# A change to a kernel

A Trainium2 kernel in Tile. Each change is traced through the code before it is run; then its result is given, and at the end why.

## The inputs

From the reference program:

~~~python
D_MODEL = 2048
BATCH = 1
SEQ = 256
DEPTH = 1
DEC_BATCH = 8
DEC_SEQ = 8
PAST_LEN = 2048
PAGE_SIZE = 128
N_HEADS = 4
D_QK = 256
D_V = 512
D_MLSTM = N_HEADS * D_V
D_CONV = D_MODEL
CONV_W = 31
D_FF = 5632
CHUNK = 128
LN_EPS = 1e-5
ALPHA = (2.0 * DEPTH) ** 0.25
BETA = (8.0 * DEPTH) ** -0.25
_SIZES = (N_HEADS * D_QK, N_HEADS * D_QK, D_MLSTM, D_MLSTM, N_HEADS, N_HEADS,
          D_CONV, D_CONV, D_MODEL, D_MODEL)
D_IN = int(sum(_SIZES))
SPLIT_IDX = [int(s) for s in np.cumsum(_SIZES)[:-1]]
kernel_name = "hybrid_mlstm_conformer_decoder_step"
_first_inputs = setup_inputs
_narrow_inputs = setup_inputs
~~~

The reference program's inputs, by name, type and shape:

~~~text
x_prompt: float32 [1, 256, 2048]
x_sample: float32 [8, 8, 2048]
state_C: float32 [1, 8, 4, 256, 512]
state_n: float32 [1, 8, 4, 256]
state_m: float32 [1, 8, 4]
cache_conv: float32 [1, 8, 30, 2048]
ffn1_w1: float32 [1, 2048, 5632]
ffn1_w3: float32 [1, 2048, 5632]
ffn1_w2: float32 [1, 5632, 2048]
ln1_g: float32 [1, 2048]
ln1_b: float32 [1, 2048]
w_in: float32 [1, 2048, 14344]
b_igate: float32 [1, 4]
b_fgate: float32 [1, 4]
mh_norm_g: float32 [1, 2048]
conv_w: float32 [1, 31, 2048]
conv_b: float32 [1, 2048]
conv_ln_g: float32 [1, 2048]
conv_ln_b: float32 [1, 2048]
w_out: float32 [1, 2048, 2048]
ln2_g: float32 [1, 2048]
ln2_b: float32 [1, 2048]
ffn2_w1: float32 [1, 2048, 5632]
ffn2_w3: float32 [1, 2048, 5632]
ffn2_w2: float32 [1, 5632, 2048]
ln3_g: float32 [1, 2048]
ln3_b: float32 [1, 2048]
~~~

## The kernel

This version passes the check below.

~~~python
import collections
import functools
import numpy as np
import concourse.bass as bass
import concourse.tile as tile
from concourse import mybir
F32 = mybir.dt.float32
F32R = mybir.dt.float32r
AF = mybir.ActivationFunctionType
ALU = mybir.AluOpType
P = 128
D = 2048
KD = D // P
DFF = 5632
KF = DFF // P
SEQ = 256
NB = 8
NS = 8
TS = NB * NS
T = SEQ + TS
H = 4
DQK = 256
DV = 512
CW = 31
HIST = CW - 1
EPS = 1e-5
ALPHA = 2.0 ** 0.25
NQ = 4
QH = KF // NQ
CB = 8
PB = 4
SEGW = HIST + NS
Q0, K0, V0, O0, A0, G0, GA0, GB0 = 0, 8, 16, 32, 48, 64, 80, 96
GATE_COL = 2 * H * DQK + 2 * H * DV
def w_in_schedule():
    def qkv(h):
        return ([("q", 2 * h + j) for j in range(2)] + [("k", 2 * h + j) for j in range(2)]
                + [("v", 4 * h + j) for j in range(4)])
    def oga(h):
        return [x for j in range(4) for x in (("o", 4 * h + j), ("ga", 4 * h + j))]
    others = qkv(0) + qkv(1) + oga(0) + qkv(2) + oga(1) + qkv(3)
    groups = [[("a", 0), ("g", 0), ("a", 1), ("g", 1)]]
    steps = range(2, KD)
    done = 0
    for n, i in enumerate(steps):
        groups += [[("a", i)], [("g", i)]]
        upto = len(others) * (n + 1) // len(steps)
        groups += [[x] for x in others[done:upto]]
        done = upto
    tail = oga(2) + [("gb", j) for j in range(KD)] + oga(3)
    return groups + [[x] for x in tail]
W_IN_BASE = {"q": Q0, "k": K0, "v": V0, "o": O0, "a": A0, "g": G0, "ga": GA0, "gb": GB0}
def ffn_schedule():
    out = []
    for q in range(NQ):
        f0 = q * QH
        rest = list(range(f0, f0 + QH))
        if q == 0:
            out.append(("up", q, rest[:2]))
            rest = rest[2:]
        out += [("up", q, [f]) for f in rest]
        out += [("down", q, [m]) for m in range(KD)]
    return out
def w_out_schedule():
    return [[0, 1, 2, 3]] + [[m] for m in range(4, KD)]
def block_order():
    order = []
    def ffn(n):
        for kind, q, ms in ffn_schedule():
            if kind == "up":
                order.extend((f"ffn{n}_w{j}", k, m) for k in range(KD) for m in ms for j in (1, 3))
            else:
                order.extend((f"ffn{n}_w2", k, m) for m in ms for k in range(q * QH, (q + 1) * QH))
    ffn(1)
    for group in w_in_schedule():
        order.extend(("w_in", k, W_IN_BASE[x] + i) for k in range(KD) for x, i in group)
    for ms in w_out_schedule():
        order.extend(("w_out", k, m) for k in range(KD) for m in ms)
    ffn(2)
    return order
PARAMS = ["ln1_g", "ln1_b", "conv_b", "conv_ln_g", "conv_ln_b", "mh_norm_g", "ln2_g", "ln2_b", "ln3_g", "ln3_b"]
ROWS = 32 + H
R_M, R_K, R_E, R_W, R_N = 0, T, 2 * T, 3 * T, 1024
C_ID, C_TRI, C_BTRI, C_PICK, C_GATE, C_SEL = 0, 128, 256, 320, 352, 360
C_N = C_SEL + H * P
class Stream:
    AHEAD = 3
    RAW_AHEAD = 3
    def __init__(self, nc, pool, src, n_blocks):
        self.nc, self.pool, self.src = nc, pool, src
        self.n_chunks, self.n_parts = n_blocks // CB, n_blocks // PB
        self.raw, self.parts = {}, {}
        self.next_raw = self.next_split = 0
        self.i = 0
    def load(self, pieces=1):
        c = self.next_raw
        self.next_raw += 1
        t = self.pool.tile([P, CB * P], F32, tag="wraw", name="wraw", bufs=4)
        n = CB * P // pieces
        for i in range(pieces):
            s = slice(i * n, (i + 1) * n)
            self.nc.sync.dma_start(out=t[:, s], in_=self.src[c][:, s])
            yield
        self.raw[c] = t
    def _split(self, p):
        nc = self.nc
        c, j = divmod(p, CB // PB)
        raw = self.raw[c][:, j * PB * P:(j + 1) * PB * P]
        if (j + 1) * PB == CB:
            del self.raw[c]
        hi = self.pool.tile([P, PB * P], F32R, tag="whi", name="whi", bufs=5)
        lo = self.pool.tile([P, PB * P], F32R, tag="wlo", name="wlo", bufs=5)
        nc.scalar.activation(hi, raw, AF.Copy)
        nc.vector.tensor_tensor(out=lo, in0=raw, in1=hi.bitcast(F32), op=ALU.subtract)
        self.parts[p] = (hi, lo)
    def advance(self, p):
        while self.next_raw < min(p // (CB // PB) + self.RAW_AHEAD + 1, self.n_chunks):
            for _ in self.load():
                pass
        while self.next_split < min(p + self.AHEAD + 1, self.n_parts):
            self._split(self.next_split)
            self.next_split += 1
    def get(self):
        p, j = divmod(self.i, PB)
        if j == 0:
            self.parts.pop(p - 1, None)
            self.advance(p)
        self.i += 1
        hi, lo = self.parts[p]
        s = slice(j * P, (j + 1) * P)
        return hi[:, s], lo[:, s]
class Kernel:
    TICK = 4
    def __init__(self, tc, a):
        self.tc, self.nc, self.a = tc, tc.nc, a
        self.lanes = [collections.deque() for _ in range(4)]
        self.blocks = 0
    def later(self, gen, lane=0):
        self.lanes[lane].append(gen)
    def step(self, lane):
        if lane:
            try:
                next(lane[0])
            except StopIteration:
                lane.popleft()
    def tick(self):
        for lane in self.lanes:
            self.step(lane)
    def drain(self, lanes, done):
        while not done():
            assert any(self.lanes[i] for i in lanes)
            for i in lanes:
                self.step(self.lanes[i])
    def t(self, name, dtype=F32, shape=None):
        return self.tp.tile(shape or [P, T], dtype, tag="t", name=name)
    def acc(self, n=T):
        return self.ps.tile([P, n], F32, tag="acc", name="acc", bufs=5)
    def sm(self, shape, name):
        return self.ps.tile(shape, F32, tag="sm", name=name, bufs=3)
    def mm3(self, ps, block, xh, xl, first, last):
        hi, lo = block
        mm = self.nc.tensor.matmul
        mm(ps, hi, xh, start=first, stop=False)
        mm(ps, hi, xl, start=False, stop=False)
        mm(ps, lo, xh, start=False, stop=last)
    def gemm(self, accs, xs):
        n = len(xs)
        for k, (xh, xl) in enumerate(xs):
            for ps in accs:
                self.mm3(ps, self.stream.get(), xh, xl, k == 0, k == n - 1)
                self.blocks += 1
                if self.blocks % self.TICK == 0:
                    self.tick()
    def col(self, name, k):
        i = PARAMS.index(name) * KD + k
        return self.par[:, i:i + 1]
    def scol(self, name, factor, k):
        return self.scaled[name, factor][:, k:k + 1]
    def rsqrt(self, r, v):
        nc = self.nc
        t = self.t("rsq")
        nc.scalar.activation(t, v, AF.Ln)
        nc.scalar.activation(r, t, AF.Exp, scale=-0.5)
        nc.scalar.activation(t, r, AF.Square)
        nc.vector.tensor_tensor(out=t, in0=t, in1=v, op=ALU.mult)
        return nc.vector.scalar_tensor_tensor(out=r, in0=t, scalar=-3.0, in1=r, op0=ALU.add, op1=ALU.mult)
    def tanh_half(self, x, bias=None):
        t = self.t("th")
        self.nc.scalar.activation(t, x, AF.Tanh, scale=0.5, **({} if bias is None else {"bias": bias}))
        return t
    def sigmoid(self, x, bias=None):
        t = self.tanh_half(x, bias)
        self.nc.vector.tensor_scalar(t, t, 0.5, 0.5, op0=ALU.mult, op1=ALU.add)
        return t
    def preload_log(self):
        self.tc.keep_in_program_order(self.nc.scalar.preload_act_table_set("natural_log_exp_and_others"))
    def split(self, x, names=("xh", "xl")):
        nc = self.nc
        hi, lo = self.t(names[0], F32R), self.t(names[1], F32R)
        nc.scalar.activation(hi, x, AF.Copy)
        nc.vector.tensor_tensor(out=lo, in0=x, in1=hi.bitcast(F32), op=ALU.subtract)
        return hi, lo
    def total(self, ps, n, x, start=True, stop=True):
        for i, part in enumerate(self.split(x)):
            self.nc.tensor.matmul(ps, self.one_r[n], part, start=start and i == 0, stop=stop and i == 1)
    def ahead(self, j, z, name):
        nc = self.nc
        hi, lo = (self.t(x, F32R, [P, T + 2]) for x in ("eh", "el"))
        g = self.col(name + "_g", j)
        nc.scalar.activation(hi[:, :T], z, AF.Copy, scale=g)
        nc.vector.scalar_tensor_tensor(out=lo[:, :T], in0=z, scalar=g, in1=hi[:, :T].bitcast(F32), op0=ALU.mult, op1=ALU.subtract)
        for x, src in zip((hi, lo), self.gb[name]):
            nc.vector.tensor_copy(x[:, T:], src[:, j, :].bitcast(F32))
        return hi, lo
    def normed(self, ps, norm):
        nc = self.nc
        w = self.mp.tile([P, 2], F32, tag="w2", name="w2", bufs=4)
        nc.vector.tensor_copy(w, ps[:, T:])
        t = self.t("late")
        nc.vector.tensor_tensor(out=t, in0=ps[:, :T], in1=norm.r, op=ALU.mult)
        nc.vector.scalar_tensor_tensor(out=t, in0=norm.mr, scalar=w[:, 0:1], in1=t, op0=ALU.mult, op1=ALU.subtract)
        nc.scalar.activation(t, t, AF.Identity, scale=0.5, bias=w[:, 1:2])
        return t
    def first_group(self, count, norm, name):
        accs = [self.acc(T + 2) for _ in range(count)]
        ys = []
        def tiles():
            for k in range(KD):
                ys.append(self.affine_split(*norm.scaled(k, name)))
                norm.z[k] = None
                yield
        self.later(tiles(), 1)
        self.gemm(accs, norm.early)
        self.drain((1,), lambda: len(ys) == KD)
        norm.early.clear()
        return [self.normed(ps, norm) for ps in accs], ys
    def joined(self, x, name):
        t = self.t(name)
        hi, lo = x
        self.nc.gpsimd.tensor_tensor(out=t, in0=hi.bitcast(F32), in1=lo.bitcast(F32), op=ALU.add)
        return t
    def build(self):
        tc, nc, a = self.tc, self.nc, self.a
        with (
            tc.tile_pool(name="const", bufs=1) as cp,
            tc.tile_pool(name="w", bufs=2) as wp,
            tc.tile_pool(name="t", bufs=72) as tp,
            tc.tile_pool(name="m", bufs=2) as mp,
            tc.tile_pool(name="ps", bufs=2, space=bass.MemoryType.PSUM) as ps,
        ):
            self.tp, self.mp, self.ps = tp, mp, ps
            st = self.stream = Stream(nc, wp, a["wst"], len(block_order()))
            xs = []
            def x(n):
                k = len(xs)
                n = min(n, KD - k)
                raw = mp.tile([P, n * T], F32, tag="c0", name="xraw", bufs=3)
                nc.sync.dma_start(out=raw, in_=a["xT"][:, k * T:(k + n) * T])
                xs.extend(self.split(raw[:, i * T:(i + 1) * T]) for i in range(n))
            x(1)
            for _ in st.load(CB // PB):
                x(1)
            while len(xs) < KD:
                if st.next_raw <= st.RAW_AHEAD:
                    for _ in st.load():
                        pass
                x(2 if len(xs) < 7 else 3)
            self.consts(cp)
            norm = self.ffn(1, xs)
            mix, ys = self.mixer(norm)
            norm = self.out_proj(mix, ys)
            self.last_norm(self.ffn(2, None, norm))
    def consts(self, cp):
        nc, a = self.nc, self.a
        cst = cp.tile([P, C_N], F32, name="cst")
        nc.sync.dma_start(out=cst, in_=a["cst"])
        self.ident = cst[:, C_ID:C_ID + P]
        self.tri = cst[:, C_TRI:C_TRI + P]
        self.btri = cst[:TS, C_BTRI:C_BTRI + TS]
        self.pick = cst[:, C_PICK:C_PICK + NB // 2 * NS]
        self.pick_g = cst[:4 * H, C_GATE:C_GATE + 2 * H]
        self.par = cp.tile([P, len(PARAMS) * KD], F32, name="par")
        nc.sync.dma_start(out=self.par, in_=a["par"])
        self.cw = cp.tile([P, KD, CW], F32, name="cw")
        nc.sync.dma_start(out=self.cw, in_=a["cw"])
        self.wg = cp.tile([P, KD, 2 * H], F32, name="wg")
        nc.sync.dma_start(out=self.wg, in_=a["wg"])
        self.gbias = cp.tile([P, 2 * H], F32, name="gbias")
        nc.sync.dma_start(out=self.gbias, in_=a["gbias"].partition_broadcast(P))
        self.n0 = cp.tile([P, H, 2, NB], F32, name="n0")
        nc.sync.dma_start(out=self.n0, in_=a["n0"])
        self.m0 = cp.tile([H, NB], F32, name="m0")
        nc.sync.dma_start(out=self.m0, in_=a["m0"])
        self.nn = cp.tile([P, H, 2, 1 + NB], F32, name="nn")
        self.ones = cp.tile([P, P], F32, name="ones")
        nc.vector.memset(self.ones, 1.0)
        self.mean_d = cp.tile([P, P], F32, name="mean_d")
        nc.vector.memset(self.mean_d, 1.0 / D)
        self.minus_mean = cp.tile([P, P], F32, name="minus_mean")
        nc.vector.memset(self.minus_mean, -1.0 / D)
        self.one_r = {}
        for n in (1, D, D // 2, DV):
            self.one_r[n] = cp.tile([P, P], F32R, name=f"one_{n}")
            nc.vector.tensor_scalar(self.one_r[n], self.ones, 1.0 / n, None, op0=ALU.mult)
        self.gb = {}
        for n in ("ln1", "ln2"):
            i = PARAMS.index(n + "_g")
            src = self.par[:, i * KD:(i + 2) * KD].rearrange("p (c k) -> p k c", c=2)
            hi, lo = (cp.tile([P, KD, 2], F32R, name=f"{n}_{x}") for x in ("hi", "lo"))
            nc.scalar.activation(hi, src, AF.Copy)
            nc.vector.tensor_tensor(out=lo, in0=src, in1=hi.bitcast(F32), op=ALU.subtract)
            self.gb[n] = hi, lo
        self.scaled = {}
        for f, names in (-0.5, [n for n in PARAMS if n.endswith("_g")]), (-0.125, ["mh_norm_g"]), (0.5, ["conv_ln_b"]):
            for n in names:
                if (n, f) not in self.scaled and not (n == "mh_norm_g" and f == -0.5):
                    t = cp.tile([P, KD], F32, name=f"{n}_scaled")
                    i = PARAMS.index(n) * KD
                    nc.vector.tensor_scalar(t, self.par[:, i:i + KD], f, None, op0=ALU.mult)
                    self.scaled[n, f] = t
        self.ident_r = cp.tile([P, P], F32R, name="ident_r")
        nc.vector.tensor_copy(self.ident_r, self.ident)
        self.sel = cp.tile([ROWS, H * P], F32R, name="sel")
        nc.vector.tensor_copy(self.sel, cst[:ROWS, C_SEL:C_SEL + H * P])
    def ffn(self, n, xs, norm=None):
        nc = self.nc
        z = [None] * KD
        hs = {}
        new = Norm(self, z, EPS / ALPHA ** 2, "ln1" if n == 1 else None, KD)
        for kind, q, ms in ffn_schedule():
            if kind == "up":
                if xs is None:
                    accs, xs = self.first_group(2 * len(ms), norm, "ln2")
                else:
                    accs = [self.acc() for _ in range(2 * len(ms))]
                    self.gemm(accs, xs)
                for j, f in enumerate(ms):
                    s = self.t("s")
                    nc.scalar.activation(s, accs[2 * j], AF.Silu)
                    hh = self.t("h")
                    nc.vector.tensor_tensor(out=hh, in0=s, in1=accs[2 * j + 1], op=ALU.mult)
                    hs[f] = self.split(hh, ("hh", "hl"))
                    if f == KF - 1:
                        self.preload_log()
                continue
            m, = ms
            if q == 0:
                z[m] = self.joined(xs[m], "z")
            ps = self.acc()
            self.gemm([ps], [hs[f] for f in range(q * QH, (q + 1) * QH)])
            nc.vector.scalar_tensor_tensor(out=z[m], in0=ps, scalar=0.5 / ALPHA, in1=z[m], op0=ALU.mult, op1=ALU.add)
            if q == NQ - 1:
                if m == 0:
                    xs.clear()
                new.add(m)
            if m == KD - 1:
                for f in range(q * QH, (q + 1) * QH):
                    del hs[f]
        new.finish()
        return new
    def last_norm(self, norm):
        nc = self.nc
        by_pe, by_pool = (0, 4, 8, 12), (3, 7, 11, 15)
        z, d = norm.z, {}
        def centre(k):
            eng = nc.gpsimd if k in by_pool else nc.vector
            eng.tensor_tensor(out=z[k], in0=z[k], in1=norm.mean, op=ALU.subtract)
            d[k] = z[k]
        with self.tc.issue_after(norm.sums.ins):
            for k in by_pe:
                d[k] = self.acc()
                nc.tensor.matmul(d[k], self.ident, z[k], start=True, stop=False)
                nc.tensor.matmul(d[k], self.minus_mean, norm.s, start=False, stop=True)
        for k in (3, 7, 1):
            centre(k)
        with self.tc.issue_after(norm.var.ins):
            for k in (2, 5, 6, 9, 11, 15):
                centre(k)
        first = None
        for k in list(d) + [k for k in range(KD) if k not in d]:
            with self.tc.issue_after((norm.last if k in d else first).ins):
                if k not in d:
                    centre(k)
                eng = nc.gpsimd if k in by_pool else nc.vector
                mul = eng.tensor_tensor(out=z[k], in0=d[k], in1=norm.r, op=ALU.mult)
                if eng is nc.vector and first is None:
                    first = mul
                g, b = self.scol("ln3_g", -0.5, k), self.col("ln3_b", k)
                if k % 3 == 1:
                    nc.vector.tensor_scalar(z[k], z[k], g, b, op0=ALU.mult, op1=ALU.add)
                else:
                    nc.scalar.activation(z[k], z[k], AF.Identity, scale=g, bias=b)
                nc.sync.dma_start(out=self.a["yT"][k], in_=z[k])
    def affine_split(self, u, b):
        nc = self.nc
        hi, lo = self.t("xh", F32R), self.t("xl", F32R)
        nc.scalar.activation(hi, u, AF.Identity, bias=b)
        nc.vector.scalar_tensor_tensor(out=lo, in0=u, scalar=b, in1=hi.bitcast(F32), op0=ALU.add, op1=ALU.subtract)
        return hi, lo
    def gates_product(self, ys):
        nc, mp = self.nc, self.mp
        w = mp.tile([P, KD, 2, 2 * H], F32R, tag="wgp", name="wgp", bufs=1)
        nc.scalar.activation(w[:, :, 0, :], self.wg, AF.Copy)
        nc.vector.tensor_tensor(out=w[:, :, 1, :], in0=self.wg, in1=w[:, :, 0, :].bitcast(F32), op=ALU.subtract)
        g8 = self.acc()[:4 * H, :]
        for k, parts in enumerate(ys):
            for i, x in enumerate(parts):
                nc.tensor.matmul(g8, w[:, k].rearrange("p i h -> p (i h)"), x, start=k + i == 0, stop=k == KD - 1 and i == 1)
        self.later(self.gates(g8))
    def gates(self, g8):
        nc, mp = self.nc, self.mp
        mm = nc.tensor.matmul
        row = lambda name: self.t(name)[:H, :]
        grow = self.t("grow")[:4 * H, :]
        nc.scalar.activation(grow, g8, AF.Copy)
        yield
        tp = self.sm([P, 3, 2 * H], "gt")
        for i, n in enumerate((P, P, TS)):
            mm(tp[:n, i, :], grow[:, i * P:i * P + n], self.pick_g, start=True, stop=True)
        gt = mp.tile([P, 3, 2 * H], F32, tag="gt", name="gt", bufs=1)
        nc.vector.memset(gt, 0.0)
        gb = self.gbias.unsqueeze(1).to_broadcast([P, 3, 2 * H])
        for sl in (np.s_[:, 0:2, :], np.s_[:TS, 2:3, :]):
            nc.vector.tensor_tensor(out=gt[sl], in0=tp[sl], in1=gb[sl], op=ALU.add)
        ig, fg = gt[:, :, 0:H], gt[:, :, H:2 * H]
        sp = mp.tile([P, 3, H], F32, tag="sp", name="sp", bufs=1)
        nc.scalar.activation(sp, fg, AF.Abs)
        nc.scalar.activation(sp, sp, AF.Exp, scale=-1.0)
        nc.scalar.activation(sp, sp, AF.Ln, bias=1.0)
        lf = mp.tile([P, 3, H], F32, tag="lf", name="lf", bufs=1)
        nc.vector.scalar_tensor_tensor(out=lf, in0=fg, scalar=0.0, in1=sp, op0=ALU.min, op1=ALU.subtract)
        yield
        yield
        bp = self.sm([P, 3, H], "bp")
        mm(bp[:, 0, :], self.tri, lf[:, 0, :], start=True, stop=True)
        mm(bp[:, 1, :], self.ones, lf[:, 0, :], start=True, stop=False)
        mm(bp[:, 1, :], self.tri, lf[:, 1, :], start=False, stop=True)
        mm(bp[:TS, 2, :], self.btri, lf[:TS, 2, :], start=True, stop=True)
        b = mp.tile([P, 3, H], F32, tag="b", name="b", bufs=1)
        acol = mp.tile([P, 3, H], F32, tag="acol", name="acol", bufs=1)
        for sl in (np.s_[:, 0:2, :], np.s_[:TS, 2, :]):
            nc.vector.tensor_copy(b[sl], bp[sl])
            nc.vector.tensor_tensor(out=acol[sl], in0=ig[sl], in1=b[sl], op=ALU.subtract)
        yield
        yield
        ap_, bp_ = self.sm([H, T], "arow"), self.sm([H, T], "brow")
        for i, n in enumerate((P, P, TS)):
            nc.tensor.transpose(ap_[:, i * P:i * P + n], acol[:n, i, :], self.ident[:n, :n])
            nc.tensor.transpose(bp_[:, i * P:i * P + n], b[:n, i, :], self.ident[:n, :n])
        arow, brow = row("arow"), row("brow")
        nc.scalar.activation(brow, bp_, AF.Copy)
        nc.vector.tensor_copy(arow, ap_)
        yield
        seg = lambda x: x.rearrange("h (g e) -> h g e", e=NS)
        cur, s = arow, 1
        while s < SEQ:
            new = row("mrow")
            if s < NS:
                nc.vector.tensor_copy(new, cur)
                o3, n3 = seg(cur[:, SEQ:]), seg(new[:, SEQ:])
                nc.vector.tensor_tensor(out=n3[:, :, s:], in0=o3[:, :, s:], in1=o3[:, :, :NS - s], op=ALU.max)
            else:
                nc.vector.tensor_copy(new[:, :s], cur[:, :s])
                nc.vector.tensor_copy(new[:, SEQ:], cur[:, SEQ:])
            nc.vector.tensor_tensor(out=new[:, s:SEQ], in0=cur[:, s:SEQ], in1=cur[:, :SEQ - s], op=ALU.max)
            cur = new
            s *= 2
            yield
        rows = mp.tile([H, R_N], F32, tag="c0", name="rows", bufs=3)
        mrow, wk, em, wr = (rows[:, o:o + n] for o, n in ((R_M, T), (R_K, T), (R_E, T), (R_W, TS)))
        m0b = self.m0.unsqueeze(2).to_broadcast([H, NB, NS])
        nc.vector.tensor_scalar(mrow[:, :SEQ], cur[:, :SEQ], 0.0, None, op0=ALU.max)
        nc.vector.tensor_tensor(out=seg(mrow[:, SEQ:]), in0=seg(cur[:, SEQ:]), in1=m0b, op=ALU.max)
        nc.vector.tensor_scalar(wk[:, :SEQ], arow[:, :SEQ], mrow[:, SEQ - 1:SEQ], None, op0=ALU.subtract)
        last = seg(mrow[:, SEQ:])[:, :, NS - 1:].to_broadcast([H, NB, NS])
        nc.vector.tensor_tensor(out=seg(wk[:, SEQ:]), in0=seg(arow[:, SEQ:]), in1=last, op=ALU.subtract)
        nc.scalar.activation(wk, wk, AF.Exp)
        nc.vector.tensor_tensor(out=em, in0=brow, in1=mrow, op=ALU.add)
        mnew = mp.tile([H, 1 + NB], F32, tag="mnew", name="mnew", bufs=1)
        nc.vector.tensor_copy(mnew[:, 0:1], em[:, SEQ - 1:SEQ])
        nc.vector.tensor_copy(mnew[:, 1:], seg(em[:, SEQ:])[:, :, NS - 1])
        nc.scalar.activation(em, em, AF.Exp, scale=-1.0)
        nc.vector.tensor_tensor(out=seg(wr), in0=m0b, in1=seg(mrow[:, SEQ:]), op=ALU.subtract)
        nc.scalar.activation(wr, wr, AF.Exp)
        yield
        parts = mp.tile([ROWS, R_N], F32R, tag="parts", name="parts", bufs=1)
        nc.vector.memset(parts.bitcast(F32), 0.0)
        nc.scalar.activation(parts[:H], rows, AF.Copy)
        nc.vector.tensor_tensor(out=parts[32:32 + H], in0=rows, in1=parts[:H].bitcast(F32), op=ALU.subtract)
        self.acol, self.rows = acol, parts
        yield
        nc.sync.dma_start(out=self.a["m_new"], in_=mnew)
    def conv(self, i, acc_a, acc_g, done):
        nc, mp, a = self.nc, self.mp, self.a
        pu = mp.tile([P, HIST + SEQ], F32, tag="pu", name="pu", bufs=2)
        nc.gpsimd.memset(pu[:, :HIST], 0.0)
        us = mp.tile([P, NB, SEGW], F32, tag="us", name="us", bufs=2)
        nc.sync.dma_start(out=us[:, :, :HIST], in_=a["cache"][i])
        sg = self.sigmoid(acc_g)
        three = lambda x: x.rearrange("p (g e) -> p g e", e=NS)
        nc.vector.tensor_tensor(out=pu[:, HIST:], in0=sg[:, :SEQ], in1=acc_a[:, :SEQ], op=ALU.mult)
        nc.vector.tensor_tensor(out=us[:, :, HIST:], in0=three(sg[:, SEQ:]), in1=three(acc_a[:, SEQ:]), op=ALU.mult)
        y = self.t("cy")
        srcs = lambda w: (pu[:, w:w + SEQ], us[:, :, w:w + NS])
        outs = lambda x: (x[:, :SEQ], three(x[:, SEQ:]))
        yield
        for out, src in zip(outs(y), srcs(0)):
            nc.scalar.activation(out, src, AF.Identity, scale=self.cw[:, i, 0:1], bias=self.col("conv_b", i))
        yield
        for w in range(1, CW):
            tap = self.cw[:, i, w:w + 1]
            if i % 2:
                x = mp.tile([P, T], F32, tag="tap", name="tap", bufs=2)
                for out, src in zip(outs(x), srcs(w)):
                    nc.scalar.activation(out, src, AF.Copy, scale=tap)
                nc.gpsimd.tensor_tensor(out=y, in0=y, in1=x, op=ALU.add)
            else:
                for out, src in zip(outs(y), srcs(w)):
                    nc.vector.scalar_tensor_tensor(out=out, in0=src, scalar=tap, in1=out, op0=ALU.mult, op1=ALU.add)
            yield
            if w == 3:
                nc.sync.dma_start(out=a["conv_p"][i], in_=pu[:, SEQ:])
                nc.sync.dma_start(out=a["conv_s"][i], in_=us[:, :, NS:])
        done(y)
    def twofold(self, x, inner):
        nc = self.nc
        c = self.mp.tile([P, NB, 2, 2, NS], F32R, tag="cat", name="cat", bufs=3)
        hi, lo = (c[:, :, :, 0, :], c[:, :, :, 1, :]) if inner else (c[:, :, 0, :, :], c[:, :, 1, :, :])
        x4 = x.rearrange("p (g e) -> p g e", e=NS).unsqueeze(2).to_broadcast([P, NB, 2, NS])
        nc.scalar.activation(hi, x4, AF.Copy)
        nc.vector.tensor_tensor(out=lo, in0=x4, in1=hi.bitcast(F32), op=ALU.subtract)
        return c.rearrange("p b i j e -> p (b i j e)")
    def head(self, h, q, k, v):
        nc, mp, a = self.nc, self.mp, self.a
        mm = nc.tensor.matmul
        seg = lambda x: x.rearrange("p (g e) -> p g e", e=NS)
        c0 = {}
        def load(b):
            if b < NB:
                c0[b] = mp.tile([P, 2, DV], F32, tag="c0", name="c0", bufs=3)
                nc.sync.dma_start(out=c0[b], in_=a["C0"][b, h])
        rb = mp.tile([P, R_N], F32, tag="rb", name="rb", bufs=1)
        for c in range(0, R_N, 512):
            pb = self.sm([P, 512], "pb")
            mm(pb, self.sel[:, h * P:(h + 1) * P], self.rows[:, c:c + 512], start=True, stop=True)
            nc.scalar.activation(rb[:, c:c + 512], pb, AF.Copy)
        mb, wk, em, wi = (rb[:, o:o + n] for o, n in ((R_M, T), (R_K, T), (R_E, T), (R_W, TS)))
        wc = seg(wi)[:, :, NS - 1]
        load(0)
        yield
        dt = mp.tile([P, 448], F32, tag="dt", name="dt", bufs=1)
        for c0_, c1, t0, n, i in ((0, 256, 0, P, 0), (256, 384, P, P, 1), (384, 448, SEQ, TS, 2)):
            nc.vector.tensor_scalar(dt[:n, c0_:c1], mb[:n, t0:t0 + c1 - c0_], self.acol[:n, i, h:h + 1], 0.0, op0=ALU.subtract, op1=ALU.max)
        sp = self.sm([P, 448], "sp")
        for c0_, c1, t0, s0, n in ((0, 256, 0, 0, P), (256, 384, P, P, P), (384, 448, SEQ, SEQ, TS)):
            for j in range(2):
                mm(sp[:n, c0_:c1], k[j][:, s0:s0 + n], q[j][:, t0:t0 + c1 - c0_], start=j == 0, stop=j == 1)
        nc.scalar.activation(dt[:, :384], dt[:, :384], AF.Exp, scale=-1.0)
        nc.scalar.activation(dt[:TS, 384:], dt[:TS, 384:], AF.Exp, scale=-1.0)
        yield
        for c0_, n, msk in ((0, P, self.tri), (256, P, self.tri), (384, TS, self.btri)):
            w = msk.shape[1]
            nc.vector.tensor_tensor(out=dt[:n, c0_:c0_ + w], in0=dt[:n, c0_:c0_ + w], in1=msk, op=ALU.mult)
        yield
        pt = mp.tile([P, 448], F32, tag="pt", name="pt", bufs=1)
        nc.vector.tensor_tensor(out=pt[:, :384], in0=dt[:, :384], in1=sp[:, :384], op=ALU.mult)
        nc.vector.tensor_tensor(out=pt[:TS, 384:], in0=dt[:TS, 384:], in1=sp[:TS, 384:], op=ALU.mult)
        ph, pl = (mp.tile([P, 448], F32R, tag=x, name=x, bufs=1) for x in ("ph", "pl"))
        yield
        for n, cs in (P, slice(0, 384)), (TS, slice(384, 448)):
            nc.scalar.activation(ph[:n, cs], pt[:n, cs], AF.Copy)
            nc.vector.tensor_tensor(out=pl[:n, cs], in0=pt[:n, cs], in1=ph[:n, cs].bitcast(F32), op=ALU.subtract)
        kw = [self.t("kw") for _ in range(2)]
        for j in range(2):
            nc.vector.tensor_tensor(out=kw[j], in0=k[j], in1=wk, op=ALU.mult)
        k.clear()
        yield
        for j in range(2):
            nn = self.nn[:, h, j, :]
            nc.vector.tensor_reduce(out=nn[:, 0:1], in_=kw[j][:, :SEQ], axis=mybir.AxisListType.X, op=ALU.add)
            ns = mp.tile([P, NB], F32, tag="ns", name="ns", bufs=2)
            nc.vector.tensor_reduce(out=ns, in_=seg(kw[j][:, SEQ:]), axis=mybir.AxisListType.X, op=ALU.add)
            nc.vector.tensor_tensor(out=nn[:, 1:], in0=self.n0[:, h, j, :], in1=wc, op=ALU.mult)
            nc.vector.tensor_tensor(out=nn[:, 1:], in0=nn[:, 1:], in1=ns, op=ALU.add)
        yield
        vt, kt = [], []
        for i, n in enumerate((P, P, TS)):
            tv = self.sm([P, DV], "tv")
            for j in range(4):
                nc.tensor.transpose(tv[:n, j * P:(j + 1) * P], v[j][:, i * P:i * P + n], self.ident)
            x = [mp.tile([P, DV], F32R, tag=f"v{p}{i}", name="vt", bufs=1) for p in "hl"]
            nc.scalar.activation(x[0][:n], tv[:n], AF.Copy)
            nc.vector.tensor_tensor(out=x[1][:n], in0=tv[:n], in1=x[0][:n].bitcast(F32), op=ALU.subtract)
            vt.append(x)
            yield
        tk = self.sm([P, 2 * DQK], "tk")
        for i in range(2):
            for j in range(2):
                nc.tensor.transpose(tk[:, (2 * i + j) * P:(2 * i + j + 1) * P], kw[j][:, i * P:(i + 1) * P], self.ident)
        kt = [mp.tile([P, 2 * DQK], F32R, tag=f"k{p}", name="kt", bufs=1) for p in "hl"]
        nc.scalar.activation(kt[0], tk, AF.Copy)
        nc.vector.tensor_tensor(out=kt[1], in0=tk, in1=kt[0].bitcast(F32), op=ALU.subtract)
        yield
        qs, qc = [], []
        qn = self.sm([P, T], "qn")
        one = self.one_r[1]
        for x in (ph, pl):
            mm(qn[:, :SEQ], one, x[:, :SEQ], start=x is ph, stop=False)
            mm(qn[:, P:SEQ], one, x[:, 256:384], start=False, stop=x is pl)
        for x in (ph, pl):
            mm(qn[:, SEQ:], one[:TS, :], x[:TS, 384:], start=x is ph, stop=False)
        for j in range(2):
            x = mp.tile([P, TS], F32, tag="qs", name="qs", bufs=2)
            nc.vector.tensor_tensor(out=x, in0=q[j][:, SEQ:], in1=wi, op=ALU.mult)
            qs.append(x)
        q.clear()
        yield
        xs = []
        for j in range(2):
            x = mp.tile([P, NB, NS], F32, tag="qn0", name="qn0", bufs=2)
            nc.vector.tensor_tensor(out=x, in0=seg(qs[j]), in1=self.n0[:, h, j, :].unsqueeze(2).to_broadcast([P, NB, NS]), op=ALU.mult)
            xs.append(x.rearrange("p g e -> p (g e)"))
            qc.append(self.twofold(qs[j], True))
        yield
        for j in range(2):
            mm(qn[:, SEQ:], self.ones, xs[j], start=False, stop=j == 1)
        den = self.t("den")
        nc.scalar.activation(den, qn, AF.Abs)
        nc.vector.tensor_tensor(out=den, in0=den, in1=em, op=ALU.max)
        nc.vector.reciprocal(den, den)
        yield
        cn = mp.tile([P, 2, DV], F32, tag="c0", name="cn", bufs=3)
        for j in range(2):
            js = slice(j * P, (j + 1) * P)
            cp = self.sm([P, DV], "cp")
            for i in range(2):
                block = [x[:, i * DQK + j * P:i * DQK + (j + 1) * P] for x in kt]
                self.mm3(cp, block, *vt[i], i == 0, i == 1)
            nc.scalar.activation(cn[:, j, :], cp, AF.Copy)
            yield
        load(1)
        vs = [self.sm([P, DV], "vs") for _ in range(2)]
        for j in range(4):
            c = self.twofold(v[j][:, SEQ:], True)
            yield
            for g in range(2):
                mm(vs[g][:, j * P:(j + 1) * P], c[:, g * P:(g + 1) * P], self.ident_r, start=True, stop=True)
            if j == 0:
                nc.sync.dma_start(out=a["C_p"][h], in_=cn)
        v.clear()
        vst = [mp.tile([P, DV], F32R, tag=f"vst{g}", name=f"vst{g}", bufs=1) for g in range(2)]
        for g in range(2):
            nc.scalar.activation(vst[g], vs[g], AF.Copy)
        ks = self.sm([P, 2, DQK], "ks")
        for j in range(2):
            c = self.twofold(kw[j][:, SEQ:], False)
            yield
            for g in range(2):
                mm(ks[:, g, j * P:(j + 1) * P], c[:, g * P:(g + 1) * P], self.ident_r, start=True, stop=True)
        del kw
        kst = mp.tile([P, 2, DQK], F32R, tag="kst", name="kst", bufs=1)
        nc.scalar.activation(kst, ks, AF.Copy)
        st = mp.tile([P, 2, DV], F32, tag="st", name="st", bufs=1)
        def halves(b):
            out = []
            for j in range(2):
                hi = mp.tile([P, DV], F32R, tag="chi", name="chi", bufs=2)
                lo = mp.tile([P, DV], F32R, tag="clo", name="clo", bufs=2)
                nc.scalar.activation(hi, c0[b][:, j, :], AF.Copy)
                nc.vector.tensor_tensor(out=lo, in0=c0[b][:, j, :], in1=hi.bitcast(F32), op=ALU.subtract)
                out.append((hi, lo))
            return out
        parts = halves(0)
        yield
        for b in range(NB):
            g, i = divmod(b, NB // 2)
            r = slice(32 * i, 32 * (i + 1))
            bs = slice(32 * b, 32 * (b + 1))
            ip = self.sm([P, DV], "ip")
            for j in range(2):
                for n, x in enumerate(parts[j]):
                    mm(ip[:32, :], qc[j][:, bs], x, start=j == 0 and n == 0, stop=j == 1 and n == 1)
            nc.scalar.activation(st[r, g, :], ip[:32, :], AF.Copy)
            yield
            for j in range(2):
                cp = self.sm([P, DV], "cps")
                mm(cp, kst[r, g, j * P:(j + 1) * P], vst[g][r, :], start=True, stop=True, tile_position=(32 * i, 0))
                nc.vector.scalar_tensor_tensor(out=c0[b][:, j, :], in0=c0[b][:, j, :], scalar=wc[:, b:b + 1], in1=cp, op0=ALU.mult, op1=ALU.add)
            if b + 1 < NB:
                parts = halves(b + 1)
            yield
            nc.sync.dma_start(out=a["C_s"][b, h], in_=c0.pop(b))
            load(b + 2)
            yield
        hv = []
        for i in range(4):
            f = slice(i * P, (i + 1) * P)
            num = self.sm([P, T], "num")
            for c, n, t, cs, first, last in (
                (0, P, slice(0, SEQ), slice(0, SEQ), True, False),
                (1, P, slice(P, SEQ), slice(256, 384), False, True),
                (2, TS, slice(SEQ, T), slice(384, 448), True, False),
            ):
                self.mm3(num[:, t], [x[:n, f] for x in vt[c]], ph[:n, cs], pl[:n, cs], first, last)
            for g in range(2):
                s = slice(SEQ + g * TS // 2, SEQ + (g + 1) * TS // 2)
                mm(num[:, s], st[:, g, f], self.pick, start=False, stop=g == 1)
            x = self.t("hv")
            nc.vector.tensor_tensor(out=x, in0=den, in1=num, op=ALU.mult)
            hv.append(x)
            yield
        def mean(xs):
            s = self.t("s")
            nc.vector.tensor_tensor(out=s, in0=xs[0], in1=xs[1], op=ALU.add)
            for x in xs[2:]:
                nc.vector.tensor_tensor(out=s, in0=s, in1=x, op=ALU.add)
            return s
        s = mean(hv)
        yield
        yield
        mu = self.sm([P, T], "mean")
        self.total(mu, DV, s)
        yield
        sq = []
        for x in hv:
            nc.vector.tensor_tensor(out=x, in0=x, in1=mu, op=ALU.subtract)
            s = self.t("sq")
            nc.scalar.activation(s, x, AF.Square)
            sq.append(s)
        yield
        s = mean(sq)
        yield
        yield
        var = self.sm([P, T], "var")
        self.total(var, DV, s)
        rs, v = self.t("rs"), self.t("v")
        nc.vector.tensor_scalar(v, var, EPS, None, op0=ALU.add)
        self.rsqrt(rs, v)
        self.heads[h] = (hv, rs)
    def mixer(self, before):
        nc = self.nc
        cy = [None] * KD
        self.heads = {}
        norm = Norm(self, cy, EPS)
        parts, pend, so = {}, {}, {}
        mix = [None] * KD
        gated = set()
        ys = None
        def mixed(i):
            if i in so and i in gated:
                x = so.pop(i)
                nc.vector.scalar_tensor_tensor(out=x, in0=cy[i], scalar=0.5, in1=x, op0=ALU.mult, op1=ALU.add)
                cy[i] = None
                mix[i] = self.split(x, ("mh", "ml"))
        def conv_done(i, y):
            cy[i] = y
            norm.add(i)
            if norm.n == KD:
                norm.finish()
                self.later(conv_out(), 1)
        def conv_out():
            for j in range(KD):
                u, b = norm.scaled(j, "conv_ln")
                s = self.sigmoid(u, self.scol("conv_ln_b", 0.5, j))
                nc.vector.scalar_tensor_tensor(out=u, in0=u, scalar=b, in1=s, op0=ALU.add, op1=ALU.mult)
                self.silu_done = j + 1
                yield
        self.silu_done = 0
        for n, group in enumerate(w_in_schedule()):
            if ys is None:
                accs, ys = self.first_group(len(group), before, "ln1")
            else:
                accs = [self.acc() for _ in group]
                self.gemm(accs, ys)
            for (x, i), ps in zip(group, accs):
                if x in "qkv":
                    t = self.t(x)
                    nc.scalar.activation(t, ps, AF.Copy, scale=DQK ** -0.5 if x == "k" else 1.0)
                    h = i // (4 if x == "v" else 2)
                    parts.setdefault((x, h), []).append(t)
                    if x == "v" and i % 4 == 3:
                        self.later(self.head(h, *(parts.pop((y, h)) for y in "qkv")))
                elif x == "a":
                    pend[i] = ps
                elif x == "g":
                    self.later(self.conv(i, pend.pop(i), ps, functools.partial(conv_done, i)), 2 + i % 2)
                    self.step(self.lanes[2 + i % 2])
                elif x == "gb":
                    s = self.tanh_half(ps)
                    self.drain((2, 3, 1), lambda: self.silu_done > i)
                    nc.vector.scalar_tensor_tensor(out=cy[i], in0=s, scalar=1.0, in1=cy[i], op0=ALU.add, op1=ALU.mult)
                    gated.add(i)
                    mixed(i)
                elif x == "o":
                    s = self.tanh_half(ps)
                    self.drain((0,), lambda: i // 4 in self.heads)
                    hv, rs = self.heads[i // 4]
                    hx = hv[i % 4]
                    nc.vector.scalar_tensor_tensor(out=hx, in0=hx, scalar=self.scol("mh_norm_g", -0.125, i), in1=rs, op0=ALU.mult, op1=ALU.mult)
                    nc.vector.scalar_tensor_tensor(out=hx, in0=s, scalar=1.0, in1=hx, op0=ALU.add, op1=ALU.mult)
                else:
                    s = self.tanh_half(ps)
                    hv, _ = self.heads[i // 4]
                    so[i], hv[i % 4] = hv[i % 4], None
                    nc.vector.scalar_tensor_tensor(out=so[i], in0=s, scalar=1.0, in1=so[i], op0=ALU.add, op1=ALU.mult)
                    mixed(i)
            if n == 2:
                self.gates_product(ys)
        return mix, ys
    def out_proj(self, mix, ys):
        nc = self.nc
        nc.sync.dma_start(out=self.a["n_new"], in_=self.nn)
        self.preload_log()
        z = [None] * KD
        norm = Norm(self, z, EPS / ALPHA ** 2, "ln2", 12)
        for m in range(KD):
            z[m] = self.joined(ys[m], "z")
            ys[m] = None
        for ms in w_out_schedule():
            accs = [self.acc() for _ in ms]
            self.gemm(accs, mix)
            for m, ps in zip(ms, accs):
                nc.vector.scalar_tensor_tensor(out=z[m], in0=ps, scalar=1.0 / ALPHA, in1=z[m], op0=ALU.mult, op1=ALU.add)
                norm.add(m)
        mix.clear()
        norm.finish()
        return norm
class Norm:
    HALF = KD // 2
    def __init__(self, k, z, eps, name=None, room=0):
        self.k, self.z, self.nc, self.eps = k, z, k.nc, eps
        self.name, self.room, self.own = name, room, room > 0
        self.s = self.q = self.c = None
        self.early = []
        self.late = False
        self.n, self.done, self.seen = 0, [], set()
    def _add(self, x, y):
        self.nc.vector.tensor_tensor(out=x, in0=x, in1=y, op=ALU.add)
    def _shift(self, j):
        eng = self.nc.gpsimd if self.own else self.nc.vector
        eng.tensor_tensor(out=self.z[j], in0=self.z[j], in1=self.c, op=ALU.subtract)
    def _square(self, z):
        t = self.k.t("sq")
        self.nc.scalar.activation(t, z, AF.Square)
        if self.q is None:
            self.q = t
        else:
            self._add(self.q, t)
    def _ahead(self, upto):
        while self.name and len(self.early) < upto:
            j = len(self.early)
            self.early.append(self.k.ahead(j, self.z[j], self.name))
    def center(self):
        nc, k = self.nc, self.k
        yield
        yield
        p = k.sm([P, T], "c")
        k.total(p, D // 2, self.s)
        c = k.t("nc")
        nc.scalar.activation(c, p, AF.Copy)
        nc.vector.scalar_tensor_tensor(out=self.s, in0=c, scalar=-float(self.HALF), in1=self.s, op0=ALU.mult, op1=ALU.add)
        self.c = c
        if self.own:
            for j in set(range(KD)) - self.seen:
                self._shift(j)
        for n in range(KD):
            if n == len(self.done):
                break
            j = self.done[n]
            self._shift(j)
            if n >= self.HALF:
                self._add(self.s, self.z[j])
            self._square(self.z[j])
            self._ahead(min(n + 1, self.room))
            yield
        self.late = True
    def add(self, m):
        k, z = self.k, self.z
        if self.n == KD - 1:
            k.drain((1,), lambda: self.late)
        self.n += 1
        self.seen.add(m)
        if self.n <= self.HALF:
            if self.n == 1:
                self.s = k.t("ns")
                k.nc.vector.tensor_copy(self.s, z[m])
            else:
                self._add(self.s, z[m])
            self.done.append(m)
            if self.n == self.HALF:
                k.later(self.center(), 1)
        elif self.c is None:
            self.done.append(m)
        else:
            if not self.own:
                self._shift(m)
            self._add(self.s, z[m])
            self._square(z[m])
            if self.late:
                self._ahead(min(self.n, self.room))
    def finish(self):
        nc, k = self.nc, self.k
        ps, pq = k.sm([P, T], "ps"), k.sm([P, T], "pq")
        if self.name or not self.own:
            k.total(ps, D, self.s)
            k.total(pq, D, self.q)
        else:
            nc.tensor.matmul(ps, k.mean_d, self.s, start=True, stop=True)
            self.sums = nc.tensor.matmul(pq, k.mean_d, self.q, start=True, stop=True)
        self._ahead(KD)
        v, self.r, self.mean = k.t("v"), k.t("r"), k.t("mean")
        nc.scalar.activation(v, ps, AF.Square)
        self.var = nc.vector.scalar_tensor_tensor(out=v, in0=pq, scalar=self.eps, in1=v, op0=ALU.add, op1=ALU.subtract)
        nc.scalar.activation(self.mean, ps, AF.Copy)
        self.last = k.rsqrt(self.r, v)
        if self.name:
            self.mr = k.t("mr")
            nc.vector.tensor_tensor(out=self.mr, in0=self.mean, in1=self.r, op=ALU.mult)
    def scaled(self, j, name):
        nc, k, z = self.nc, self.k, self.z[j]
        eng = nc.gpsimd if self.own and j % 4 else nc.vector
        eng.tensor_tensor(out=z, in0=z, in1=self.mean, op=ALU.subtract)
        nc.vector.scalar_tensor_tensor(out=z, in0=z, scalar=k.scol(name + "_g", -0.5, j), in1=self.r, op0=ALU.mult, op1=ALU.mult)
        return z, k.col(name + "_b", j)
def _layout(inputs):
    f = {k: np.asarray(v) for k, v in inputs.items()}
    x = np.concatenate([f["x_prompt"].reshape(SEQ, D), f["x_sample"].reshape(TS, D)], 0)
    w_in = f["w_in"][0]
    g0, g1 = GATE_COL, GATE_COL + 2 * H
    mats = {n: f[n][0] for n in ("ffn1_w1", "ffn1_w3", "ffn1_w2", "ffn2_w1", "ffn2_w3", "ffn2_w2", "w_out")}
    mats["w_in"] = np.concatenate([w_in[:, :g0], w_in[:, g1:]], 1)
    order = block_order()
    wst = np.empty((len(order) // CB, P, CB, P), np.float32)
    for i, (n, k, m) in enumerate(order):
        wst[i // CB, :, i % CB, :] = mats[n][k * P:(k + 1) * P, m * P:(m + 1) * P]
    cst = np.zeros((P, C_N), np.float32)
    cst[:, C_ID:C_ID + P] = np.eye(P)
    cst[:, C_TRI:C_TRI + P] = np.triu(np.ones((P, P)))
    for b in range(NB):
        r = slice(b * NS, (b + 1) * NS)
        cst[r, C_BTRI + b * NS:C_BTRI + (b + 1) * NS] = np.triu(np.ones((NS, NS)))
    for b in range(NB // 2):
        for part in range(2):
            r = 32 * b + part * NS
            cst[r:r + NS, C_PICK + b * NS:C_PICK + (b + 1) * NS] = np.eye(NS)
    for part in range(2):
        cst[part * 2 * H:(part + 1) * 2 * H, C_GATE:C_GATE + 2 * H] = np.eye(2 * H)
    for h in range(H):
        for r in (h, 32 + h):
            cst[r, C_SEL + h * P:C_SEL + (h + 1) * P] = 1.0
    c = np.ascontiguousarray
    return {
        "xT": c(x.T.reshape(KD, P, T).transpose(1, 0, 2)).reshape(P, KD * T),
        "wst": wst.reshape(len(order) // CB, P, CB * P),
        "wg": c(w_in[:, g0:g1].reshape(KD, P, 2 * H).transpose(1, 0, 2)),
        "gbias": c(np.concatenate([f["b_igate"][0], f["b_fgate"][0]])),
        "cst": cst,
        "par": c(np.stack([f[n][0].reshape(KD, P) for n in PARAMS], 0).transpose(2, 0, 1).reshape(P, -1)),
        "cw": c(f["conv_w"][0].reshape(CW, KD, P).transpose(2, 1, 0)),
        "cache": c(f["cache_conv"][0].reshape(NB, HIST, KD, P).transpose(2, 3, 0, 1)),
        "C0": c(f["state_C"][0].reshape(NB, H, 2, P, DV).transpose(0, 1, 3, 2, 4)),
        "n0": c(f["state_n"][0].reshape(NB, H, 2, P).transpose(3, 1, 2, 0)),
        "m0": c(f["state_m"][0].T),
    }
_OUTS = {
    "yT": (KD, P, T),
    "C_p": (H, P, 2, DV), "C_s": (NB, H, P, 2, DV), "n_new": (P, H, 2, 1 + NB), "m_new": (H, 1 + NB),
    "conv_p": (KD, P, HIST), "conv_s": (KD, P, NB, HIST),
}
def kernel(**inputs):
    import concourse.bacc as _bacc
    from concourse.bass_utils import run_bass_kernel_spmd as _run
    nc = _bacc.Bacc("TRN2", target_bir_lowering=False, num_devices=1, dynamic_dma_scratch_size=1024)
    arrays, aps = {}, {}
    for name, x in _layout(inputs).items():
        arrays[f"in_{name}"] = x
        aps[name] = nc.dram_tensor(f"in_{name}", x.shape, mybir.dt.from_np(x.dtype), kind="ExternalInput").ap()
    for name, shape in _OUTS.items():
        aps[name] = nc.dram_tensor(f"out_{name}", shape, F32, kind="ExternalOutput").ap()
    with tile.TileContext(nc, schedule_with_timeline_sim=True) as tc:
        Kernel(tc, aps).build()
    r = _run(nc, [arrays], core_ids=[0])
    o = {n: r.results[0][f"out_{n}"] for n in _OUTS}
    c = np.ascontiguousarray
    y = o["yT"].reshape(D, T).T
    m = o["m_new"]
    n = o["n_new"].transpose(3, 1, 2, 0).reshape(1 + NB, H, DQK)
    return (
        c(y[:SEQ]).reshape(1, SEQ, D),
        c(y[SEQ:]).reshape(NB, NS, D),
        c(o["C_p"].transpose(0, 2, 1, 3)).reshape(1, 1, H, DQK, DV),
        c(n[0]).reshape(1, 1, H, DQK),
        c(m[:, 0]).reshape(1, 1, H),
        c(o["conv_p"].reshape(D, HIST).T).reshape(1, 1, HIST, D),
        c(o["C_s"].transpose(0, 1, 3, 2, 4)).reshape(1, NB, H, DQK, DV),
        c(n[1:]).reshape(1, NB, H, DQK),
        c(m[:, 1:].T).reshape(1, NB, H),
        c(o["conv_s"].reshape(D, NB, HIST).transpose(1, 2, 0)).reshape(1, NB, HIST, D),
    )
~~~

## The check

Each version is built for the chip and then run in the instruction-level simulator with its race detector on. The run must end, and the outputs must be finite and agree with the reference within bounds. A version can fail by a data race, a semaphore race, a deadlock, NaN or inf, wrong values, a read of memory that it has not written, or a refusal by the build. The simulator fills memory that was never written with NaN and refuses most reads of bytes that still belong to an earlier tile. Tile gives a tile its slot at its first write; tiles of one tag take their slots in the order in which the code first writes them, while other ready work may be reordered; a deadlock over slots is found when the kernel is built.

## Change 1, to the kernel above

~~~diff
--- before.py
+++ after.py
@@ -244,7 +244,7 @@
         with (
             tc.tile_pool(name="const", bufs=1) as cp,
             tc.tile_pool(name="w", bufs=2) as wp,
-            tc.tile_pool(name="t", bufs=72) as tp,
+            tc.tile_pool(name="t", bufs=66) as tp,
             tc.tile_pool(name="m", bufs=2) as mp,
             tc.tile_pool(name="ps", bufs=2, space=bass.MemoryType.PSUM) as ps,
         ):
~~~

### Trace

1. Single hunk: in `build`, the pool `tp` goes from `bufs=72` to `bufs=66`. Everything made by `Kernel.t` shares `tag="t"`, so this is the slot count for `xh`, `xl`, `z`, `s`, `h`, `hh`, `hl`, `eh`, `el`, and the rest. No PSUM bank, hand-written semaphore, shape or index changes; the pool shrinks by six slots.

2. Space. The largest tile of the tag is `[P, T + 2]` fp32, 322 x 4 = 1288 bytes per partition. Fewer slots only reduce SBUF use, so an allocation refusal is not introduced.

3. Question: how many "t" tiles must be live together in the first feed-forward? On entry `xs` holds 16 pairs from `xs.extend(self.split(...))`, which is 32 tiles. Every `up` group reads all of them through `self.gemm(accs, xs)`, in all four quarters, and `xs.clear()` stands under `q == NQ - 1`. So the 32 hold their slots through q=0, 1 and 2 and through the up part of q=3.

4. `QH = KF // NQ` = 44 // 4 = 11. Each up unit f leaves `hs[f] = self.split(hh, ("hh", "hl"))`, two tiles, so a quarter holds 22. Each of the 16 down products reads all 22 (`[hs[f] for f in range(q * QH, (q + 1) * QH)]`), and the last reader is m=15.

5. Quarter 0, up: 32 + 22 = 54, plus short-lived `s` and `h`. This fits in 66.

6. Quarter 0, down: `z[m] = self.joined(xs[m], "z")` takes one new slot per m. After m=11 the count is 54 + 12 = 66. Does z[12] already block for ever? Its slot must come from the 22 `hs` tiles, whose last reader is the product of m=15. The products for m=12..15 write `acc` tiles, which have five slots, and they do not read z. If the scheduler lets them run ahead, four `acc` slots suffice, the `hs` tiles are freed, and z[12..15] get their places. This point may therefore be survivable; it does not settle the matter alone.

7. Quarter 1, up, taking quarter 0 as finished. Live for certain: `xs` 32, since quarters 2 and 3 still read them, and z 16, since each down quarter adds into it with `in1=z[m]`. That is 48, leaving 18 of 66.
   - First f: `s`, then `hh`, then hi and lo. `s` is freed after `nc.vector.tensor_tensor(out=hh, ...)`, and `hh` after lo is written. Two stay: 50.
   - Fourth f: 54 before, 56 after.
   - Eighth f: 62 before, with `hh`, hi and lo together 65; afterwards 64.
   - Ninth f: 64 before. `s` and `hh` make 66. After the multiply `s` is free, and hi takes its slot: 64 + `hh` + hi = 66. Now lo needs a slot.

8. Who can free a slot for that lo? `hh` is read by the very instruction that writes lo (`in0=x` in `split`), so it cannot go first. The eight finished `hs` pairs are read by the quarter's down products, each of which also needs the ninth pair and two later ones. `xs` is needed by the up products of quarters 2 and 3. z is needed by the down products. No tile among the 66 can be released without this lo.

9. Could reordering help, as in step 6? Down product m=0 of quarter 1 accumulates over k=0..10, so it needs all eleven pairs; even a partial run would not finish the later products m=1..15 that read the first pairs. Tiles of one tag are first written in code order, so no later allocation can overtake either. Even apart from temporaries, 32 + 16 + 22 = 70 must coexist during the quarter's down phase, above 66.

10. Does the same count agree with the passing code? At the eleventh f of quarter 1: 48 + 20 = 68, with `hh`, hi and lo giving 71, within 72. The original constant thus carries one spare slot here, so the counting is consistent.

11. Can background work be holding or returning slots? In ffn1 `norm=None`, and the lanes are empty until `new.add` reaches `HALF` in quarter 3. Nothing outside the lists above changes the count in quarter 1.

12. Remaining places, briefly: the second feed-forward also holds `xs` 32, z 16 and `hs` 22, so it would need the same 70; it is never reached. Races and wrong values have no new access behind them.

13. Weighing: the circular slot wait in quarter 1 of ffn1 is certain on every schedule, and a stall at z[12] in quarter 0 is possible earlier with the same kind of failure. The forecast is a deadlock over the "t" slots, found when the kernel is built.

Verdict before the run: it deadlocks (chance of passing: 2 in 100).

### Result

The version deadlocked.

~~~text
DeadlockException: Deadlock detected!
Tile pu_11303 (needed by I-11304, InstMemset from kernel.py::496) is waiting for a slot of tag 'pu' (without tag= or offset=, a tile's tag is its name) of pool 'm' (bufs=2); all of that tag's slots are held by pu_10409, pu_10419.
Tile us_11305 (needed by I-11306, InstDMACopy from kernel.py::498) is waiting for a slot of tag 'us' (without tag= or offset=, a tile's tag is its name) of pool 'm' (bufs=2); all of that tag's slots are held by us_10411, us_10421.
Tile hl_3951 (needed by I-3953, InstTensorTensor from kernel.py::201) is waiting for a slot of tag 't' of pool 't' (bufs=66); all of that tag's slots are held by h_3948, hh_2782, hh_2928, hh_3074, hh_3220, hh_3366, hh_3512, hh_3658, hh_3804, hh_3950, hl_2783, hl_2929, hl_3075, hl_3221, hl_3367, hl_3513, hl_3659, hl_3805, xh_107, xh_111, xh_119, xh_123, xh_127, xh_133, xh_137, xh_141, xh_147, xh_151, xh_155, xh_72, xh_80, xh_87, xh_95, xh_99, xl_100, xl_108, xl_112, xl_120, xl_124, xl_128, xl_134, xl_138, xl_142, xl_148, xl_152, xl_156, xl_73, xl_81, xl_88, xl_96, z_1828, z_1881, z_1932, z_1985 [cut]
Tile acc_4297 (needed by I-4298, InstMatmult from kernel.py::163) is waiting for a slot of tag 'acc' (without tag= or offset=, a tile's tag is its name) of pool 'ps' (bufs=5); all of that tag's slots are held by acc_3954, acc_3955, acc_4100, acc_4101, acc_4246.
Tile wraw_4387 (needed by I-4388, InstDMACopy from kernel.py::102) is waiting for a slot of tag 'wraw' (without tag= or offset=, a tile's tag is its name) of pool 'w' (bufs=4); all of that tag's slots are held by wraw_4247, wraw_4281, wraw_4317, wraw_4353.
Tile whi_4319 (needed by I-4321, InstActivation from kernel.py::113) is waiting for a slot of tag 'whi' (without tag= or offset=, a tile's tag is its name) of pool 'w' (bufs=5); all of that tag's slots are held by whi_4222, whi_4249, whi_4265, whi_4283, whi_4301.
[cut]
~~~

## Why change 1 failed

Another version passed the same check. Against the failing version (the hunks that bear on the fault; 2 others are left out):

~~~diff
--- before.py
+++ after.py
@@ -244,7 +244,7 @@
         with (
             tc.tile_pool(name="const", bufs=1) as cp,
             tc.tile_pool(name="w", bufs=2) as wp,
-            tc.tile_pool(name="t", bufs=66) as tp,
+            tc.tile_pool(name="t", bufs=72) as tp,
             tc.tile_pool(name="m", bufs=2) as mp,
             tc.tile_pool(name="ps", bufs=2, space=bass.MemoryType.PSUM) as ps,
         ):
~~~

The message names `hl_3951` of tag `t`, the lo tile of `split(hh, ("hh", "hl"))`, with `bufs=66`.

Its holders follow from the first feed-forward's second quarter. `xs` keeps 16 `xh` and 16 `xl`, since `xs.clear()` comes only under `q == NQ - 1` and later up products still read them. `z[m]` keeps 16 tiles to be added into. Eight finished units keep 16 tiles until the down products, which read all `QH` = 11 pairs. That is 64. The ninth unit's product (`h_3948`) and its hi (`hh_3950`) fill 66.

The list agrees: 1 `h`, 9 `hh`, 8 `hl`, 32 `xh`/`xl`; 16 places remain, and the visible ones are `z`.

`h_3948` is read by the very `tensor_tensor` that writes `hl_3951`. The pairs wait for down products that need units nine to eleven, and tiles of one tag are first written in code order. Nothing can leave. The down phase needs 32 + 16 + 22 = 70 anyway.

The waits on `acc`, `wraw`, `whi`, `pu` and `us` are likely consequences: the up products' `acc` tiles cannot be read out without a `t` slot, and a down product cannot finish without the missing pairs.

Restoring `bufs=72` cures it: the up peak is 68 + 3 = 71. The deciding rule, slots held until the last reader and first written in order, comes from the check and the message.

On a chip. The build stops while the instructions are being ordered, so no program exists and nothing reaches a chip.

The trace in hindsight. Steps 7 and 8 decided it, down to the instruction: 64 tiles kept, then the product and its hi make 66, and the ninth lo has no place. The message's holders recount to exactly that.



The result settles step 6's open doubt. Quarter 0 got past `z[12]`: the holders leave 16 places for `z` and the blocked tile belongs to the following quarter, so the later down products did run ahead and free the first quarter's pairs. Step 10's peak of 71 fits the passing version's `bufs=72`. Step 12's claim about the second feed-forward was not run. The trace named no second fault.

To carry over. When a shared tag's `bufs` is cut, add up the tiles that must coexist at the widest phase, including the temporaries of one more unit, and check whether the instruction waiting for a slot is itself the last reader of a tile that holds one.
